# A change to a kernel

A Trainium2 kernel in Tile. Each change is traced through the code before it is run; then its result is given, and at the end why.

## The inputs

From the reference program:

~~~python
D_MODEL = 1024
BATCH = 1
SEQ = 512
DEPTH = 1
DEC_BATCH = 8
DEC_SEQ = 16
PAST_LEN = 1024
CHUNK = 64
N_MEM = 256
EPS = 1e-6
A_HEADS = 8
A_HEAD_DIM = 64
A_WIDTH = A_HEADS * A_HEAD_DIM
A_PAST_CHUNKS = 8
A_WINDOW = A_PAST_CHUNKS * CHUNK
A_BAND = A_WINDOW + CHUNK
A_MAX_REL = 128
A_N_REL = 2 * A_MAX_REL + 1
B_HEADS = 4
B_HEAD_DIM = 128
B_WIDTH = B_HEADS * B_HEAD_DIM
B_CONV = 4
C_HEADS = 16
C_HEAD_DIM = 64
C_INNER = C_HEADS * C_HEAD_DIM
C_GROUPS = 2
C_STATE = 128
C_XBC = C_INNER + 2 * C_GROUPS * C_STATE
C_CONV = 4
X_HEADS = 4
X_HEAD_DIM = D_MODEL // X_HEADS
D_FF = 2816
F_CONV = 3
IN_SPLITS = (3 * A_WIDTH, 3 * B_WIDTH, B_HEADS, B_HEADS, B_WIDTH, C_INNER, C_XBC, C_HEADS, 3 * D_MODEL)
N_IN = 3 * A_WIDTH + 3 * B_WIDTH + 2 * B_HEADS + B_WIDTH + C_INNER + C_XBC + C_HEADS + 3 * D_MODEL
kernel_name = 'hybrid_chunk_stream_encoder_step'
~~~

The reference program's inputs, by name, type and shape:

~~~text
x_prompt: float32 [1, 512, 1024]
x_sample: float32 [8, 16, 1024]
cache_attn_k: float32 [1, 8, 512, 8, 64]
cache_attn_v: float32 [1, 8, 512, 8, 64]
state_b_conv: float32 [1, 8, 3, 1536]
state_b_rec: float32 [1, 8, 4, 128, 128]
state_c_conv: float32 [1, 8, 3, 1536]
state_c_ssm: float32 [1, 8, 16, 64, 128]
state_ffn_conv: float32 [1, 8, 2, 2816]
cache_mem_k: float32 [1, 8, 256, 4, 256]
cache_mem_v: float32 [1, 8, 256, 4, 256]
mem_prompt: float32 [1, 256, 1024]
norm_mix: float32 [1, 1024]
w_in: float32 [1, 1024, 9240]
a_rel_bias: float32 [1, 257, 8]
b_conv_w: float32 [1, 4, 1536]
b_a_log: float32 [1, 4]
b_dt_bias: float32 [1, 4]
b_norm: float32 [1, 128]
c_conv_w: float32 [1, 4, 1536]
c_conv_b: float32 [1, 1536]
c_dt_bias: float32 [1, 16]
c_a_log: float32 [1, 16]
c_d: float32 [1, 16]
c_norm: float32 [1, 1024]
w_br_a: float32 [1, 512, 1024]
w_br_b: float32 [1, 512, 1024]
w_br_c: float32 [1, 1024, 1024]
w_out: float32 [1, 1024, 1024]
norm_x: float32 [1, 1024]
norm_mem: float32 [1, 1024]
wx_q: float32 [1, 1024, 1024]
wx_k: float32 [1, 1024, 1024]
wx_v: float32 [1, 1024, 1024]
wx_o: float32 [1, 1024, 1024]
norm_ffn: float32 [1, 1024]
w_up: float32 [1, 1024, 5632]
f_conv_w: float32 [1, 3, 2816]
f_conv_b: float32 [1, 2816]
w_down: float32 [1, 2816, 1024]
norm_final: float32 [1024]
~~~

## The kernel

This version passes the check below. Parts that the changes do not touch are left out, as marked.

~~~python
from contextlib import ExitStack
import concourse.bass as bass
import concourse.tile as tile
from concourse import mybir
from concourse.masks import make_identity
F32 = mybir.dt.float32
F32R = mybir.dt.float32r
I32 = mybir.dt.int32
AF = mybir.ActivationFunctionType
ALU = mybir.AluOpType
AX = mybir.AxisListType
PSUM = bass.MemoryType.PSUM
DRAM = bass.MemoryType.DRAM
P = 128
D = 1024
NK = 8
NT = 5
TOK = 640
HALF = 320
FF = 2816
NFF = 22
EPS = 1e-6
NEG = -3.0e38
FA, FS, FB, FC, FP, FX = 0.3, 0.85, 1.0, 1.8, 1.2, 0.5
NGA, NGB, NGC = 5, 2, 5
FN, FR = 2.5, 1.8
FBS, FCP, FCS = 1.2, 1.5, 1.5
NWS = 1
LS, LC, LX = 3, 3, 3
SEQ = (0, 1, 2, 4, 3)
LQ = 1
SKA = 3
MAGIC = float(0x5F3759DF)
NU = 41
NQ = 16
NW = 6
NS = 18
class Enc:
    def __init__(self, ctx, tc, I, O):
        self.tc, self.nc, self.I, self.O = tc, tc.nc, I, O
        e = ctx.enter_context
        self.cst = e(tc.tile_pool(name="cst", bufs=1))
        self.xp4 = e(tc.tile_pool(name="xp4", bufs=4))
        self.up = e(tc.tile_pool(name="up", bufs=NU))
        self.wp = e(tc.tile_pool(name="wp", bufs=NW))
        self.qp = e(tc.tile_pool(name="qp", bufs=NQ))
        self.xpp = e(tc.tile_pool(name="xpp", bufs=2))
        self.sm = e(tc.tile_pool(name="sm", bufs=NS))
        self.ps = e(tc.tile_pool(name="ps", bufs=2, space=PSUM))
        self.dr = e(tc.tile_pool(name="dr", bufs=1, space=DRAM))
        self.n = 0
        self.units, self.posts, self.ended, self.done, self.credit = [], [], [], set(), 0.0
    def nm(self, s):
        self.n += 1
        return f"{s}{self.n}"
    def U(self, s, dt=F32, shape=(P, TOK)):
        return self.up.tile(list(shape), dt, name=self.nm(s), tag="U")
    def Q(self, s):
        return self.qp.tile([P, P], F32, name=self.nm(s), tag="Q")
    def SM(self, s, shape, dt=F32):
        return self.sm.tile(list(shape), dt, name=self.nm(s), tag="sm")
    def C(self, s, shape, dt=F32):
        return self.cst.tile(list(shape), dt, name=s, tag=s)
    def PD(self, s):
        return self.ps.tile([P, 2, 512], F32, name=self.nm(s), tag="D", bufs=2)
    def PP(self, s):
        return self.ps.tile([P, 512], F32, name=self.nm(s), tag="P", bufs=4)
    def add(self, name, gen, after=()):
        self.units.append((name, gen, set(after)))
    def tick(self):
        self.posts = [p for p in self.posts if next(p[1], self) is not self]
        for name in [n for n in self.ended if all(p[0] != n for p in self.posts)]:
            self.ended.remove(name)
            self.done.add(name)
    def post(self, gen):
        if gen is not None and next(gen, self) is not self:
            self.posts.append((self.units[0][0] if self.units else None, gen))
    def step(self):
        if not self.units or not self.units[0][2] <= self.done:
            return None
        name, gen, _ = self.units[0]
        for us in gen:
            return us
        self.units.pop(0)
        if any(p[0] == name for p in self.posts):
            self.ended.append(name)
        else:
            self.done.add(name)
        return 0.0
    def pump(self, us):
        self.credit += us
        while self.credit > 0:
            c = self.step()
            if c is None:
                self.credit = 0.0
                break
            self.credit -= c
    def need(self, *names):
        for name in names:
            while name not in self.done:
                if self.step() is None:
                    assert name in self.ended, name
                    self.tick()
    def drive(self, gen, k=1.0):
        for us in gen:
            self.pump(us * k)
# ... lines 107 to 120 left out
    def fmj(self, wk, X, post, m=P, c=0, nm="fm", split=False):
# ... lines 122 to 124 left out
        X = X() if callable(X) else X
# ... lines 126 to 141 left out
        def part(pair, ps, ks):
            for j, t in enumerate(pair):
                for k in ks:
                    wh, wl = wk[k]
                    xh, xl = X[k]
                    s = slice((t - t0) * P, (t - t0 + 1) * P)
                    for p, (a, b) in enumerate(((xh, wh), (xl, wh), (xh, wl))):
                        self.mm(ps[:, j, :256], a[:, s], b,
                                start=(k == 0 and p == 0), stop=(k == n - 1 and p == 2))
                    if k % 2:
                        yield 0.64
# ... lines 153 to 167 left out
    def load2(self, out, in_):
        self.nc.sync.dma_start(out, in_)
    def mm(self, out, lhsT, rhs, start=True, stop=True):
        self.nc.tensor.matmul(out, lhsT=lhsT, rhs=rhs, start=start, stop=stop)
    def tr(self, out, in_):
        b = in_.base_partition() if callable(in_.base_partition) else in_.base_partition
        k = in_.shape[0]
        self.nc.tensor.transpose(out, in_, self.ident[b:b + k, b:b + k])
    def tt(self, out, a, b, op, eng=None):
        return (eng or self.nc.vector).tensor_tensor(out, a, b, op=op)
    def stt(self, out, a, s, b, op0, op1):
        self.nc.vector.scalar_tensor_tensor(out, a, s, b, op0=op0, op1=op1)
    def act(self, out, in_, f=AF.Copy, **kw):
        self.nc.scalar.activation(out, in_, f, **kw)
    def load(self, out, in_):
        return self.nc.sync.dma_start(out, in_)
    def store(self, out, in_):
        self.nc.scalar.dma_start(out, in_)
    def split(self, h, l, x, eng=None):
        self.act(h, x)
        self.tt(l, x, h.bitcast(F32), ALU.subtract, eng)
    def rsqrt(self, v_in, scale, eps, post=1.0):
        nc, n = self.nc, v_in.shape[1]
        v = self.SM("v", [P, n])
        yi = self.SM("yi", [P, n], I32)
        t = self.SM("t", [P, n])
        nc.vector.tensor_scalar(v, v_in, scale, eps, op0=ALU.mult, op1=ALU.add)
# ... lines 195 to 205 left out
        return y
    def sumsq(self, x, acc):
        n = x.shape[1]
        junk = self.Q("junk") if n <= P else self.U("junk", shape=(P, n))
        self.act(junk[:, :n], x, AF.Square, accum_out=acc)
    def weights(self, w, c0, width, k0, nk, engs=None, loose=False):
        per = 8 * P // width
        out = []
        for a in range(0, nk, per):
            n = min(per, nk - a)
            out += self.split_w(self.raw(w, c0, width, k0 + a, n), n, width, engs, loose)
        return out
    def raw(self, w, c0, width, k0, n):
        raw = self.wp.tile([P, 8 * P // width, width], F32, name=self.nm("raw"), tag="raw", bufs=2)
        src = w[k0 * P:(k0 + n) * P, c0:c0 + width]
        self.last_raw = self.load(raw[:, :n, :], src.rearrange("(k p) c -> p k c", p=P))
        return raw
    def split_w(self, raw, n, width, engs=None, loose=False):
        out = []
        half = raw.shape[1] // 2
        for b in range(0, n, half):
            m = min(half, n - b)
            h, l = ((self.U("w" + a, F32R, (P, half, width)) if loose else
                     self.wp.tile([P, half, width], F32R, name=self.nm("w" + a), tag="w" + a)) for a in "hl")
# ... lines 230 to 237 left out
    def ones(self, name):
        t = self.C(name, [P, P])
        self.nc.gpsimd.memset(t, 1.0)
        return t
    def keep(self, t, pattern, base, cm):
        v = t
        if len(pattern) == 2:
            v = t.rearrange("p (a b) -> p a b", b=pattern[1][1])
        self.nc.gpsimd.affine_select(out=v, in_=v, pattern=pattern, compare_op=ALU.is_ge, fill=0.0,
                                     base=base, channel_multiplier=cm)
    def block(self, t, b):
        self.keep(t, [[-b, P // b], [0, b]], 0, 1)
        self.keep(t, [[b, P // b], [0, b]], b - 1, -1)
# ... lines 251 to 292 left out
    def loads(self):
        I = self.I
# ... lines 295 to 323 left out
    def params(self):
        nc = self.nc
        self.vec = []
        for j, n in enumerate(self.nrows):
            ps = self.PP("vps")
            self.tr(ps[:, :n], self.rows.pop(0)[:n, :])
            o = self.C(f"vec{j}", [P, n])
            self.act(o, ps[:, :n], scale=0.5)
            self.vec.append(o)
        self.nega = self.C("nega", [P, 20])
        self.act(self.nega, self.hp[:, 20:40], AF.Exp)
        nc.vector.tensor_single_scalar(self.nega, self.nega, -1.0, op=ALU.mult)
    def vc(self, name, i):
        j, r = self.vcol[name]
        return self.vec[j][:, r + i:r + i + 1]
    def conv_states(self):
        self.cstate = {}
        while self.cs:
            key, nf, rows, f0, n, t = self.cs.pop(0)
            if f0 == 0:
                self.cstate[key] = self.C(f"st_{key}", [P, nf, rows])
            ps = self.PP("csp")
            for j in range(n):
                self.tr(ps[:, j * rows:(j + 1) * rows], t[:rows, j * P:(j + 1) * P])
            self.act(self.cstate[key][:, f0:f0 + n, :], ps[:, :n * rows].rearrange("p (a b) -> p a b", b=rows))
    def rel_table(self):
        self.relt = self.dr.tile([P, 8, 384], F32, name="relt")
        t = self.U("rel", shape=(8, 384))
        self.load(t[:, 127:384], self.I["a_rel_rev"])
        self.nc.vector.tensor_copy(t[:, 0:127], t[:, 127:128].broadcast_to([8, 127]))
        self.store(self.relt.rearrange("q h c -> h q c"), t.unsqueeze(1).broadcast_to([8, P, 384]))
    def rel_ap(self, h, nq, c0, n):
        return bass.AP(tensor=self.relt.tensor, offset=self.relt.offset + h * 384 + 127 + c0,
                       ap=[[8 * 384 - 1, nq], [1, n]])
    def grow(self, g):
        out = []
        for j in range(2):
            t = self.U("grow", shape=(P, 512))
            self.load(t, g[j * 512:(j + 1) * 512].partition_broadcast(P))
            out.append(t)
        return out
    def XT(self, nm):
        t = [[self.xp4.tile([P, 4, TOK], F32R, name=self.nm(nm + a), tag="X", bufs=4) for _ in range(2)] for a in "hl"]
        return t, [(t[0][k // 4][:, k % 4, :], t[1][k // 4][:, k % 4, :]) for k in range(NK)]
    def token_norm(self, xs):
        nc, n = self.nc, len(xs)
        ss = self.SM("ss", [P, 2, n])
        for i, x in enumerate(xs):
            for j in range(2):
                self.sumsq(x[j][:, :512], ss[:, j, i:i + 1])
        return self.inv_rms(ss)
    def inv_rms(self, ss):
# ... lines 376 to 389 left out
        for _ in range(3):
            self.tt(t, y, w, ALU.mult)
            self.tt(t, t, y, ALU.mult)
            self.stt(y, t, 1.5, y, ALU.add, ALU.mult)
        return y
    def norm_tile(self, x, r, g):
        for j in range(2):
            xn = self.U("xn", shape=(P, 512))
            self.stt(xn, x[j][:, :512], r, g[j], ALU.mult, ALU.mult)
            ps = self.PP("nps")
            for i in range(4):
                self.tr(ps[:, i * P:(i + 1) * P], xn[:, i * P:(i + 1) * P])
            yield j, ps.rearrange("p (a b) -> p a b", b=P)
    def norm_T(self, x, gain, to, groups=((0, 1), (2, 3), (4,))):
        (H, L), _ = to
        r = None
        for tiles, nxt in zip(groups, groups[1:] + (None,)):
            r = r or self.token_norm([x[t] for t in tiles])
            yield FR
            rn = self.token_norm([x[t] for t in nxt]) if nxt else None
            for i, t in enumerate(tiles):
                s = slice(t * P, (t + 1) * P)
                for j, ps in self.norm_tile(x[t], r[:, i:i + 1], gain):
                    self.act(H[j][:, :, s], ps)
                    self.tt(L[j][:, :, s], ps, H[j][:, :, s].bitcast(F32), ALU.subtract)
                    yield FR
            r = rn
    def load_x(self, t):
        src = self.I["x_prompt"][0, t * P:(t + 1) * P] if t < 4 else \
            self.I["x_sample"].rearrange("b s d -> (b s) d")
        out = []
        for j in range(2):
            x = self.U("x", shape=(P, 512))
            self.load(x, src[:, j * 512:(j + 1) * 512])
            out.append(x)
        return out
    def conv(self, ps, key, f, hist, taps, bias, lt):
        nc = self.nc
        step = hist + 16
        base = hist + 512
        xp = self.xpp.tile([P, 688], F32, name=self.nm("xp"), tag="xp")
        nc.gpsimd.memset(xp[:, :hist], 0.0)
        smp = xp[:, base:base + 8 * step].rearrange("p (b c) -> p b c", c=step)
        nc.vector.tensor_copy(smp[:, :, :hist], self.cstate[key][:, f, :].rearrange("p (b c) -> p b c", c=hist))
        self.act(xp[:, hist:hist + HALF], ps[:, 0, :HALF])
        self.act(xp[:, hist + HALF:base], ps[:, 1, :192])
        self.act(smp[:, :, hist:], ps[:, 1, 192:HALF].rearrange("p (b c) -> p b c", c=16))
        t, i, nb = lt
        nc.gpsimd.tensor_copy(t[:, i * hist:(i + 1) * hist], xp[:, 512:512 + hist])
        nc.gpsimd.tensor_copy(
            t[:, (nb + 8 * i) * hist:(nb + 8 * i + 8) * hist].rearrange("p (b c) -> p b c", c=hist),
            xp[:, 512 + step:512 + 9 * step].rearrange("p (b c) -> p b c", c=step)[:, :, :hist])
        n = base + 8 * step - hist
        acc = self.xpp.tile([P, 688], F32, name=self.nm("xc"), tag="xc")
        if bias is None:
            nc.vector.tensor_scalar(acc[:, :n], xp[:, :n], taps[0], None, op0=ALU.mult)
        else:
            nc.vector.tensor_scalar(acc[:, :n], xp[:, :n], taps[0], bias, op0=ALU.mult, op1=ALU.add)
        for i in range(1, hist + 1):
            self.stt(acc[:, :n], xp[:, i:i + n], taps[i], acc[:, :n], ALU.mult, ALU.add)
        return acc[:, :512], acc[:, base:base + 8 * step].rearrange("p (b c) -> p b c", c=step)[:, :, :16]
    def silu_conv(self, ps, key, f, hist, taps, bias, lt, nm):
        ap, as_ = self.conv(ps, key, f, hist, taps, bias, lt)
        o = self.U(nm)
        os = o[:, 512:].rearrange("p (b c) -> p b c", c=16)
        self.act(o[:, :512], ap, AF.Tanh)
        self.act(os, as_, AF.Tanh)
        self.stt(o[:, :512], o[:, :512], 1.0, ap, ALU.add, ALU.mult)
        self.stt(os, os, 1.0, as_, ALU.add, ALU.mult)
        return o
    def store_conv(self, lt, cols, hist, op, os):
        t, _, nb = lt
        pt = self.PP("cst")
        n = 9 * hist * nb
        (self.tr if n > 64 else lambda o, x: self.mm(o, x, self.ident))(pt[:n, :P], t[:, :n])
        o = self.Q("cso")
        self.act(o[:n, :], pt[:n, :P])
        s = os[0].rearrange("b i c -> (b i) c")
        for i, c in enumerate(cols):
            self.store(op[0, 0, :, c:c + P], o[i * hist:(i + 1) * hist, :])
            self.store(s[:, c:c + P], o[(nb + 8 * i) * hist:(nb + 8 * i + 8) * hist, :])
    def decays(self, X):
        nc = self.nc
        w = self.I["w_in"][0]
        raw = self.wp.tile([P, 8, 32], F32, name="rawd", tag="raw", bufs=2)
# ... lines 475 to 487 left out
        self.tick()
        sb = self.U("dsb")
        self.act(sb.rearrange("p (a b) -> p a b", a=2), ps[:, :, :HALF])
        self.post(self.decays_post(sb))
    def decays_post(self, sb):
        nc = self.nc
        yield
        raw_ = self.Q("draw")[:, :5 * 24].rearrange("p (a b) -> p a b", b=24)
        p1, p2 = self.tr5(lambda t: sb[:, t * P:(t + 1) * P])
        for o, p in ((raw_[:, 0:4, :], p1), (raw_[:, 4:5, :], p2[:, :P])):
            nc.vector.tensor_reduce(o, p.rearrange("p (t j c) -> p t c j", j=4, c=32)[:, :, 0:24, :], axis=AX.X, op=ALU.add)
        self.beta = self.C("beta", [P, NT, 4])
        self.act(self.beta, raw_[:, :, 0:4], AF.Tanh, scale=0.5)
        nc.vector.tensor_scalar(self.beta, self.beta, 0.5, 0.5, op0=ALU.mult, op1=ALU.add)
        x = self.Q("spx")[:, :5 * 20].rearrange("p (a b) -> p a b", b=20)
        bc = self.hp[:, 0:20].unsqueeze(1).broadcast_to([P, NT, 20])
        self.tt(x, raw_[:, :, 4:24], bc, ALU.add)
        e = self.Q("spe")[:, :5 * 20].rearrange("p (a b) -> p a b", b=20)
        self.stt(e, x, -1.0, x, ALU.mult, ALU.max)
        self.act(e, e, AF.Exp, scale=-1.0)
        s = self.Q("sps")[:, :5 * 20].rearrange("p (a b) -> p a b", b=20)
        nc.vector.tensor_single_scalar(s, e, 2.0, op=ALU.add)
# ... lines 510 to 515 left out
        for k in range(7, 0, -1):
            self.stt(p, p, 1.0 / (2 * k + 1), s2, ALU.add, ALU.mult)
        self.stt(p, p, 1.0, s, ALU.add, ALU.mult)
        nc.vector.tensor_single_scalar(x, x, 0.0, op=ALU.max)
        self.sp = self.C("sp", [P, NT, 20])
        self.stt(self.sp, p, 2.0, x, ALU.mult, ALU.add)
        self.g = self.C("g", [P, NT, 20])
        self.tt(self.g, self.sp, self.nega.unsqueeze(1).broadcast_to([P, NT, 20]), ALU.mult)
        yield
        yield
        pc = self.PP("pcum")
        gp = self.g[:, 0:4, :].rearrange("p a b -> p (a b)")
        gs = self.g[:, 4, :]
        self.mm(pc[:, 0:80], self.mi, gp)
        self.mm(pc[:, 80:100], self.mi_s, gs)
        self.mm(pc[:, 100:180], self.ms, gp)
        self.mm(pc[:, 180:200], self.ms_s, gs)
        self.mm(pc[:, 200:280], self.one, gp)
        gb = self.C("gb", [P, 8, 4])
        self.tt(gb, self.blkc.unsqueeze(2).broadcast_to([P, 8, 4]),
                gs[:, 0:4].unsqueeze(1).broadcast_to([P, 8, 4]), ALU.mult)
        self.mm(pc[:, 280:312], self.one, gb.rearrange("p a b -> p (a b)"))
        ex = self.C("dex", [P, 312])
        self.act(ex, pc[:, :312], AF.Exp)
        self.gc = self.C("gc", [P, NT, 20])
        nc.vector.tensor_copy(self.gc, pc[:, 0:100].rearrange("p (a b) -> p a b", b=20))
        self.egc = ex[:, 0:100].rearrange("p (a b) -> p a b", b=20)
        self.erem = ex[:, 100:200].rearrange("p (a b) -> p a b", b=20)
        self.etot = ex[:, 200:280].rearrange("p (a b) -> p a b", b=20)
        self.etot_s = ex[:, 280:312].rearrange("p (a b) -> p a b", b=4)
        self.negc = self.C("negc", [P, NT, 4])
        nc.vector.tensor_single_scalar(self.negc, self.egc[:, :, 0:4], -1.0, op=ALU.mult)
        self.kdsc = self.C("kdsc", [P, NT, 4])
        self.tt(self.kdsc, self.erem[:, :, 0:4], self.beta, ALU.mult)
        self.dt = self.sp[:, :, 4:20]
        yield
        p1 = self.PP("gct")
        self.tr(p1[:20 * NT, :P], self.gc.rearrange("p a b -> p (a b)"))
        self.act(sb[:20 * NT, :P], p1[:20 * NT, :P])
        self.gcd = self.dr.tile([NT, 20, P], F32, name="gcd")
        self.store(self.gcd.rearrange("t h c -> (t h) c"), sb[:20 * NT, :P])
    def decay(self, out, t, h, eng=None):
        c = self.gc[:, t, h:h + 1]
        (eng or self.nc.vector).tensor_scalar(out, out, c, c, op0=ALU.min, op1=ALU.subtract)
    def tr5(self, src, cols=None):
        p1, p2 = self.PP("t5a"), self.PP("t5b")
        for t in range(4):
            self.tr(p1[:, t * P:(t + 1) * P], src(t))
        self.tr(p2[:, :P], src(4))
        return p1, p2
    def gdn_dense(self, h, X):
        nc = self.nc
        w = self.I["w_in"][0]
        bc3 = lambda ap, n: ap.unsqueeze(2).broadcast_to([P, n, P])
        r5 = lambda t: t.rearrange("p (a b) -> p a b", b=P)
        res = self.RB[h] = {}
        lt = self.Q("lt")
        def post(kind):
            f = kind * 4 + h
            def run(ps):
                c = self.silu_conv(ps, "b", f, 3, [self.vc("bcw", i * 12 + f) for i in range(4)], None,
                                   (lt, kind, 3), "bc")
# ... lines 578 to 595 left out
                if kind == 0:
                    r = self.rsqrt(ss, 1.0, EPS)
                    sc = res["sc"] = self.SM("bsc", [P, 5, NT])
                    rq, rk = r[:, :NT], r[:, NT:]
                    self.stt(sc[:, 0, :], ss[:, NT:], EPS, rk, ALU.add, ALU.mult)
                    self.tt(sc[:, 1, :], rk, rk, ALU.mult)
                    self.tt(sc[:, 2, :], sc[:, 1, :], self.kdsc[:, :, h], ALU.mult)
                    self.tt(sc[:, 1, :], sc[:, 1, :], self.beta[:, :, h], ALU.mult)
                    nc.vector.tensor_single_scalar(sc[:, 3, :], rq, P ** -0.5, op=ALU.mult)
                    self.stt(sc[:, 4, :], rq, 1.0 / P ** 2, rq, ALU.mult, ALU.mult)
                if kind < 2:
                    return
                self.store_conv((lt, 0, 3), [j * 512 + h * P for j in range(3)], 3,
                                self.O["b_conv_prompt"], self.O["b_conv_sample"])
                sc = res["sc"]
                self.tt(r5(res["kd"]), r5(res["kd"]), bc3(sc[:, 2, :], NT), ALU.mult, nc.gpsimd)
                o = res["v"] = self.U("btm")
                self.tt(r5(o[:, :512]), r5(p1), bc3(sc[:, 0, 0:4], 4), ALU.mult)
                nc.vector.tensor_scalar(o[:, 512:], p2[:, :P], sc[:, 0, 4:5], None, op0=ALU.mult)
            return run
        def gate(ps):
            gs = self.U("gs")
            gv = gs.rearrange("p (a b) -> p a b", a=2)
            self.act(gv, ps[:, :, :HALF], AF.Tanh, scale=0.5)
            self.stt(gv, gv, 1.0, ps[:, :, :HALF], ALU.add, ALU.mult)
            res["gs"] = gs
        for kind in (1, 0, 2):
            f = kind * 4 + h
            yield from self.fmj(lambda: self.weights(w, 1536 + f * P, P, 0, NK), X, post(kind), nm="bps")
        yield from self.fmj(lambda: self.weights(w, 3080 + h * P, P, 0, NK), X, gate, nm="gps")
    def gdn_solve(self, h):
        nc = self.nc
        R = self.RB[h]
        gp = nc.vector
        r5 = lambda t: t.rearrange("p (a b) -> p a b", b=P)
        b4 = lambda m: m.unsqueeze(1).broadcast_to([P, 4, P])
        b5 = lambda m: m.unsqueeze(1).broadcast_to([P, NT, P])
        kT, qT, kqs = R["k"], R["q"], R["kqs"]
        qS = kqs[:, :, 1, :]
        t5 = lambda x, t: x[:, t * P:(t + 1) * P]
        kx = lambda t: t5(kT, t)
        qx = lambda t: t5(qT, t) if t < 4 else qS
        db = self.U("db")
        self.load(r5(db), self.gcd[:, h, :].partition_broadcast(P))
        yield FBS
        for t in range(NT):
            self.decay(t5(db, t), t, h)
        self.act(db, db, AF.Exp)
        yield FBS
        self.tt(r5(db), r5(db), R["sc"][:, 1, :].unsqueeze(2).broadcast_to([P, NT, P]), ALU.mult, gp)
        ai = self.U("ai")
        self.tt(r5(ai[:, :512]), r5(db[:, :512]), b4(self.mi), ALU.mult, gp)
        self.tt(ai[:, 512:], db[:, 512:], self.mi_s, ALU.mult, gp)
        def pair(lf, rf):
            p1, p2 = self.PP("pa"), self.PP("pb")
            for t in range(4):
                self.mm(t5(p1, t), lf(t), rf(t))
            self.mm(p2[:, :P], lf(4), rf(4))
            return p1, p2
        um = self.U("um")
        p1, p2 = pair(kx, kx)
        yield FBS
        self.tt(um[:, :512], p1, db[:, :512], ALU.mult)
        self.tt(um[:, 512:], p2[:, :P], db[:, 512:], ALU.mult)
        mt = ai
        p1, p2 = pair(kx, qx)
        yield FBS
        self.tt(mt[:, :512], p1, ai[:, :512], ALU.mult)
        self.tt(mt[:, 512:], p2[:, :P], ai[:, 512:], ALU.mult)
        dn = lambda m, n: m.unsqueeze(1).broadcast_to([P, n, 32])
        pk = self.U("pk", shape=(P, 4, NT, 32))
        Y, L, E, F = (pk[:, i] for i in range(4))
        for b in range(4):
            r = slice(32 * b, 32 * b + 32)
            (nc.vector.tensor_copy if b % 2 else self.act)(Y[r], r5(um)[r, :, 32 * b:32 * b + 32])
        nc.vector.transpose(L.rearrange("p a b -> p (a b)"), Y.rearrange("p a b -> p (a b)"))
        self.tt(E, Y, dn(self.lvl[0], NT), ALU.mult)
        self.tt(E, E, dn(self.idc, NT), ALU.add)
        Lf = self.U("L", shape=(P, 512))
        p1 = self.PP("t5a")
        for t in range(4):
            self.tr(t5(p1, t), t5(um, t))
        self.act(Lf, p1)
        def blocks(lf, rf, n):
            p = self.PP("pl")[:, :n * 32].rearrange("p (a b) -> p a b", b=32)
            for t in range(n):
                for b in range(4):
                    r = slice(32 * b, 32 * b + 32)
                    self.mm(p[r, t, :], lf[r, t, :], rf[r, t, :])
            return p
        yield FBS
        for i in range(1, 5):
            n = NT if i < 4 else 4
            nc.vector.transpose(F[:, :n].rearrange("p a b -> p (a b)"), E[:, :n].rearrange("p a b -> p (a b)"))
            self.tt(Y[:, :n], blocks(L, E, n), dn(self.lvl[i], n), ALU.mult)
            yield FBS / 2
            self.tt(E[:, :n], E[:, :n], blocks(F, Y, n), ALU.subtract)
            yield FBS / 2
        Ef = um
        self.tt(Ef.rearrange("p (t b c) -> p t b c", b=4, c=32), E.unsqueeze(2).broadcast_to([P, NT, 4, 32]),
                self.blk32.rearrange("p (b c) -> p b c", c=32).unsqueeze(1).broadcast_to([P, NT, 4, 32]), ALU.mult, gp)
        nc.vector.transpose(F[:, :4].rearrange("p a b -> p (a b)"), E[:, :4].rearrange("p a b -> p (a b)"))
        for n in (32, 64):
            w = lambda x: x.rearrange("p (t c) -> p t c", c=n)
            if n == 64:
                pt = self.PP("t5a")
                for t in range(4):
                    self.tr(t5(pt, t), t5(Ef, t))
                F = self.U("F", shape=(64, 4, 64))
                self.act(F, r5(pt)[:64, :, :64])
                Y = self.U("Y", shape=(64, 4, 64))
            tops = range(0, P, 2 * n)
# ... lines 708 to 712 left out
            for c in tops:
                (nc.vector.tensor_copy if c else self.act)(Y[c:c + n, :4], p1[c:c + n])
            yield FBS
            p1 = w(self.PP("pl")[:, :4 * n])
            for c in tops:
# ... lines 718 to 726 left out
        E = Ef
        R["E"], R["mt"] = E, mt
    def gdn_run(self, h):
        nc, I, O = self.nc, self.I, self.O
        gp = nc.vector
        r5 = lambda t: t.rearrange("p (a b) -> p a b", b=P)
        R = self.RB[h]
        E, mt, kT, qT, kqs, kd, v = (R[i] for i in ("E", "mt", "k", "q", "kqs", "kd", "v"))
        t5 = lambda x, t: x[:, t * P:(t + 1) * P]
        kx = lambda t: t5(kT, t)
        qx = lambda t: t5(qT, t)
        sb = [self.U("sb", shape=(P, 4, P)) for _ in range(2)]
# ... lines 739 to 742 left out
        for t in range(NT):
# ... lines 744 to 787 left out
            else:
                for j in range(2):
# ... lines 790 to 792 left out
                    self.tt(wm, wt.unsqueeze(1).broadcast_to([P, 4, P]),
                            self.blkc[:, 4 * j:4 * j + 4].unsqueeze(2).broadcast_to([P, 4, P]), ALU.mult, gp)
                    pu = self.PP("pu")
                    self.mm(pu, t5(kd, 4), wm.rearrange("p a b -> p (a b)"))
                    self.tt(sb[j], sb[j], pu.rearrange("p (a b) -> p a b", b=P), ALU.add)
                    self.store(O["b_rec_sample"][0, 4 * j:4 * j + 4, h].rearrange("b k v -> k b v"), sb[j])
            yield FB
        ss = self.SM("oss", [P, NT])
        for t in range(NT):
            self.sumsq(t5(o, t), ss[:, t:t + 1])
        sc = R["sc"]
        self.tt(ss, ss, sc[:, 4, :], ALU.mult)
        r = self.rsqrt(ss, 1.0, EPS)
        self.tt(r, r, sc[:, 3, :], ALU.mult)
        yield FB
        self.tt(r5(o), r5(o), r.unsqueeze(2).broadcast_to([P, NT, P]), ALU.mult, gp)
        p1, p2 = self.tr5(lambda t: t5(o, t))
        y = self.U("y")
        bn = self.vc("bn", 0)
        self.stt(y[:, :512], p1, bn, R["gs"][:, :512], ALU.mult, ALU.mult)
        self.stt(y[:, 512:], p2[:, :P], bn, R["gs"][:, 512:], ALU.mult, ALU.mult)
        self.YB[h] = y
    def ssd_dense(self, g, X):
# ... lines 816 to 839 left out
    def ssd_pre(self, g, t):
        nc = self.nc
        R = self.RC[g]
        B, Cc = R["B"], R["C"]
        t5 = lambda x, t: x[:, t * P:(t + 1) * P]
        r64 = lambda t: t.rearrange("p (a b) -> p a b", b=64)
        r128 = lambda t: t.rearrange("p (a b) -> p a b", b=P)
        h0 = 8 * g
        b64 = lambda a: a.unsqueeze(2).broadcast_to([P, 8, 64])
        smp = t == 4
        mi = self.mi_s if smp else self.mi
        gp = self.nc.gpsimd
        S = R[t] = {}
        mts = S["mts"] = []
        for q in range(2):
            dx = self.U("dx", shape=(P, 4, P))
            self.load(dx, self.gcd[t, 4 + h0 + 4 * q:8 + h0 + 4 * q, :].partition_broadcast(P))
            mts.append(dx)
        pcb = self.PP("pcb")
        self.mm(pcb[:, :P], t5(B, t), t5(Cc, t))
        cbm = self.Q("cbm")
        self.tt(cbm, pcb[:, :P], mi, ALU.mult)
        px = self.PP("px")
        for i in range(4):
            self.tr(t5(px, i), t5(R["xs"][i], t))
        y = S["y"] = self.U("yc", shape=(P, 512))
        self.act(y, px)
        yield FCP
        for q, dx in enumerate(mts):
            for i in range(4):
                self.decay(dx[:, i, :], t, 4 + h0 + 4 * q + i)
            self.act(dx, dx, AF.Exp)
        xdt = S["xdt"] = self.U("xdt", shape=(P, 512))
        self.tt(r64(xdt), r64(y), b64(self.dt[:, t, h0:h0 + 8]), ALU.mult)
        self.tt(r64(y), r64(y), b64(self.hp[:, 40 + h0:48 + h0]), ALU.mult, gp)
        xd = S["xd"] = self.U("xd", shape=(P, 512))
        self.tt(r64(xd), r64(xdt), b64(self.erem[:, t, 4 + h0:12 + h0]), ALU.mult, gp)
        yield FCP
        for q, dx in enumerate(mts):
            self.tt(dx, dx, cbm.unsqueeze(1).broadcast_to([P, 4, P]), ALU.mult, nc.vector)
        if smp:
            xh, xl = self.U("xdh", F32R, (P, 512)), self.U("xdl", F32R, (P, 512))
            self.split(xh, xl, xd, gp)
            b3 = self.U("b3", F32R, (96, 4, P))
            pb = self.PP("pb3")
            for r in range(0, 96, 32):
                for q in range(4):
                    self.mm(pb[r:r + 32, q * P:(q + 1) * P], B[:, 512 + 32 * q:544 + 32 * q], self.ident)
            pbv = pb.rearrange("p (a b) -> p a b", b=P)
            self.act(b3, pbv[:96])
            self.tt(b3[32:64], pbv[32:64], b3[32:64].bitcast(F32), ALU.subtract)
            yield FCP
            xs, bs = S["xs"], S["bs"] = [], []
            for q in range(4):
                xs.append(self.U("xs3", F32R, (96, 512)))
                for r, x in ((0, xh), (32, xh), (64, xl)):
                    self.store(xs[q][r:r + 32, :].bitcast(F32), x[32 * q:32 * q + 32, :].bitcast(F32))
            for i in range(2):
                bs.append(self.U("bs3", F32R, (96, 2, 2, P)))
                self.tt(bs[i], b3[:, 2 * i:2 * i + 2, :].bitcast(F32).unsqueeze(2).broadcast_to([96, 2, 2, P]),
                        self.par[:96, :].unsqueeze(1).unsqueeze(3).broadcast_to([96, 2, 2, P]), ALU.mult, gp)
        yield FCP
    def ssd_run(self, g, t):
        nc, O = self.nc, self.O
        gp = nc.vector
        R = self.RC[g]
        S, Cc, Bt = R[t], R["C"], R["Bt"]
        t5 = lambda x, t: x[:, t * P:(t + 1) * P]
        r64 = lambda t: t.rearrange("p (a b) -> p a b", b=64)
        r128 = lambda t: t.rearrange("p (a b) -> p a b", b=P)
        h0 = 8 * g
        b64 = lambda a: a.unsqueeze(2).broadcast_to([P, 8, 64])
        y, xd, xdt, mts = S["y"], S["xd"], S["xdt"], S["mts"]
        py = self.PP("py")
        for i in range(8):
            self.mm(py[:, i * 64:(i + 1) * 64], mts[i // 4][:, i % 4, :], xdt[:, i * 64:(i + 1) * 64])
        self.tt(y, y, py, ALU.add)
        yield FC
        eg = self.egc[:, t, 4 + h0:12 + h0]
        if t == 4:
            yield from self.ssd_sample(g, Cc, S["xs"], S["bs"], y, eg)
        else:
            hst = R.get("h")
            if t > 0:
                po = self.PP("pyo")
                self.mm(po, t5(Cc, t), hst)
                yo = self.U("yo", shape=(P, 512))
                self.tt(r64(yo), r64(po), b64(eg), ALU.mult)
                self.tt(y, y, yo, ALU.add, nc.gpsimd)
            pst = self.PP("pst")
            self.mm(pst, t5(Bt, t), xd)
            hn = self.U("hst", shape=(P, 512))
            if t == 0:
                self.act(hn, pst)
            else:
                self.tt(r64(hn), r64(hst), b64(self.etot[:, t, 4 + h0:12 + h0]), ALU.mult, gp)
                self.tt(hn, hn, pst, ALU.add)
            R["h"] = hn
            yield FC
        if t == 3:
            pf = self.PP("pf")
            for i in range(4):
                self.tr(t5(pf, i), t5(R["h"], i))
            hf = self.U("hf", shape=(P, 512))
            self.act(hf, pf)
            self.store(O["c_ssm_prompt"][0, 0, h0:h0 + 8].rearrange("(i a) p n -> (a p) i n", a=2), r128(hf))
        self.ys[g][t] = y
    def ssd_sample(self, g, Cc, xs, bs, y, eg):
        nc, I, O = self.nc, self.I, self.O
        gp = nc.vector
        h0 = 8 * g
        r64 = lambda t: t.rearrange("p (a b) -> p a b", b=64)
        b64 = lambda a: a.unsqueeze(2).broadcast_to([P, 8, 64])
        ep = self.PP("ep")
        gr = self.U("gr", shape=(P, 8, 64))
# ... lines 955 to 966 left out
        def fetch(q):
            scs.append([self.U("sc", shape=(P, 4, P)) for _ in range(2)])
            for j in range(2):
                self.load2(scs[-1][j], src[:, 2 * q + j])
# ... lines 971 to 1011 left out
            def cb(pair, ps):
                n = len(pair)
                zt = self.U("zt", shape=(P, 2, 256))
                self.act(zt[:, :n, :], ps[:, :n, :256], AF.Tanh, scale=0.5)
                self.stt(zt[:, :n, :], zt[:, :n, :], 1.0, ps[:, :n, :256], ALU.add, ALU.mult)
                for j, t in enumerate(pair):
                    yv = ys[t][:, q * 256:(q + 1) * 256]
                    self.tt(yv, yv, zt[:, j, :], ALU.mult)
                    self.act(zt[:, j, :], yv, AF.Square, accum_out=self.css[:, 2 * g + q, t:t + 1])
# ... lines 1021 to 1047 left out
    def gates(self, X, gcol, tgs, mts):
        w = self.I["w_in"][0]
        for mt in mts:
            def run(ps):
                tg = tgs[mt] = self.U("tg")
                self.act(tg.rearrange("p (a b) -> p a b", a=2), ps[:, :, :HALF], AF.Tanh, scale=0.5)
            yield from self.fmj(lambda: self.weights(w, gcol + mt * P, P, 0, NK), X, run, nm="gps")
    def branch(self, X, Y, wbr, gcol, tgs, first):
        ahead = max(len(tgs), 1)
        yield from self.gates(X, gcol, tgs, range(len(tgs), ahead))
        Y = Y()
# ... lines 1059 to 1061 left out
            def run(ps):
                tg = tgs.pop(mt)
                tv = tg.rearrange("p (a b) -> p a b", a=2)
                self.stt(tv, tv, 1.0, ps[:, :, :HALF], ALU.add, ALU.mult)
                if first:
                    self.m.append(tg)
                else:
                    self.tt(self.m[mt], self.m[mt], tg, ALU.add)
# ... lines 1070 to 1076 left out
    def halves(self, ys):
        out = []
        for y in ys:
            h, l = self.U("yh", F32R), self.U("yl", F32R)
            self.split(h, l, y)
            out.append((h, l))
        return out
    def attn_v(self, X, wks):
        O = self.O
        V = self.V = [self.U("V", shape=(P, 512)) for _ in range(NT)]
        for pair in ((0, 1), (2, 3), (4,)):
            for c in range(2):
                def cb(pair, ps):
                    for j, t in enumerate(pair):
                        self.act(V[t][:, c * 256:(c + 1) * 256], ps[:, j, :256])
                yield from self.tmj(lambda: wks[c], X, cb, tiles=pair)
            for t in pair:
                self.store(O["attn_v_prompt"][0, 0].rearrange("s h d -> s (h d)")[t * P:(t + 1) * P] if t < 4 else
                           O["attn_v_sample"][0].rearrange("b s h d -> (b s) (h d)"), V[t])
# ... lines 1096 to 1126 left out
    def softmax(self, e, n, negm, mask=None):
        nc = self.nc
        ss = self.SM("esum", [P, 1])
        self.act(e, e, AF.Exp, bias=negm, accum_out=ss)
        rs = self.SM("ers", [P, 1])
        nc.vector.reciprocal(rs, ss)
        nc.vector.tensor_scalar(e, e, rs, None, op0=ALU.mult)
    def prompt_bias(self, p):
        nc = self.nc
        out = []
        for h in range(2):
            b = self.U("bias", shape=(P, 512))
            self.load(b[:, 256:], self.rel_ap(2 * p + h, P, 0, 256))
            nc.gpsimd.tensor_copy(b[:, 0:256], b[:, 256:257].broadcast_to([P, 256]))
            nc.vector.memset(b[0:64, 448:512], NEG)
            out.append(b)
        return out
    def attn_prompt(self):
        nc = self.nc
        V = self.V
# ... lines 1147 to 1180 left out
        bias, pend = {0: self.bias0}, []
# ... lines 1182 to 1286 left out
    def add_proj(self, w, X, x, k0=0, nk=NK, nm="ap", tiles=range(NT), t0=0, engs=None, cols=range(4), last=None,
                 late=False):
        for c in cols:
            def cb(pair, ps):
                for j, t in enumerate(pair):
                    xv = x[t][c // 2][:, (c % 2) * 256:(c % 2) * 256 + 256]
                    self.tt(xv, xv, ps[:, j, :256], ALU.add)
            wk = self.weights(w, c * 256, 256, k0, nk, engs)
            yield from self.tmj(lambda: wk, X, cb, tiles=tiles, nm=nm, t0=t0, late=late and c == cols[0])
            if last:
                yield from self.tmj(lambda: wk, last, cb, tiles=(4,), nm=nm, t0=4)
            del wk
    def mem_norm(self):
        g = self.grow(self.I["norm_mem"][0])
        T = [[self.U("mT" + a, F32R, (P, 2, 256)) for _ in range(4)] for a in "hl"]
# ... lines 1302 to 1315 left out
    def mem_kv(self):
        I, O = self.I, self.O
        res = []
        for name, w in (("mem_k_prompt", I["wx_k"][0]), ("mem_v_prompt", I["wx_v"][0])):
            T = [[self.U("mkv", shape=(P, 512)) for _ in range(2)] for _ in range(2)]
# ... lines 1321 to 1323 left out
                def cb(pair, ps):
                    for j, t in enumerate(pair):
                        self.act(T[t][c // 2][:, (c % 2) * 256:(c % 2) * 256 + 256], ps[:, j, :256])
                        if c % 2:
                            x = T[t][c // 2]
                            self.store(dst[t * P:(t + 1) * P, (c // 2) * 512:(c // 2 + 1) * 512], x)
                            if name == "mem_v_prompt":
                                T[t][c // 2] = [self.U("mv", F32R, (P, 512)) for _ in range(2)]
                                self.split(*T[t][c // 2], x, self.nc.gpsimd)
# ... lines 1333 to 1335 left out
            if len(res) == 1:
                K = T
# ... lines 1338 to 1394 left out
    def cross_sample(self, b, q, OX, S):
# ... lines 1396 to 1401 left out
        R = {}
        def fetch(b):
            K = S["K", b] = []
            for kt in range(2):
                k = [self.U("xck", shape=(P, 512)) for _ in range(2)]
                for i in range(2):
                    self.load2(k[i], ck[b, kt][:, i * 512:(i + 1) * 512])
                K.append(k)
        def scores():
            if b == 0:
                fetch(0)
            K = S["K", b]
# ... lines 1414 to 1480 left out
    def ffn(self, x, X):
        I, O = self.I, self.O
        wu, wd = I["w_up"][0], I["w_down"][0]
        lt = None
        for f0, n in ((0, 8), (8, 8), (16, 6)):
            H = []
# ... lines 1487 to 1491 left out
                def gate(ps, f=f, lt=lt, nb=nb, s=s):
                    s.append(self.silu_conv(ps, "f", f, 2, [self.vc("fcw", i * NFF + f) for i in range(3)],
                                            self.vc("fcb", f), (lt, f % 4, nb), "fs"))
                    yield
                    if f % 4 == nb - 1:
                        self.store_conv((lt, 0, nb), [(f - f % 4 + i) * P for i in range(nb)], 2,
                                        O["ffn_conv_prompt"], O["ffn_conv_sample"])
                def up(ps, s=s):
                    t = s[0]
                    sv = t.rearrange("p (a b) -> p a b", a=2)
                    self.tt(sv, sv, ps[:, :, :HALF], ALU.mult)
                    h, l = self.U("hh", F32R), self.U("hl", F32R)
                    self.split(h, l, t)
                    H.append((h, l))
# ... lines 1506 to 1523 left out
                def cb(pair, ps):
                    for j, t in enumerate(pair):
                        xv = x[t][1][:, c * 256:(c + 1) * 256]
                        self.tt(xv, xv, ps[:, j, :256], ALU.add)
                        self.sumsq(xv, ss[:, 1 + c, t:t + 1])
# ... lines 1529 to 1536 left out
    def run(self):
        I = self.I
# ... lines 1539 to 1547 left out
        X = self.XT("xT")
# ... lines 1549 to 1554 left out
        X = X[1]
# ... lines 1556 to 1615 left out
        Y = []
# ... lines 1617 to 1619 left out
        M = []
# ... lines 1621 to 1631 left out
        _, X = to
        self.need("MK")
        q, qs = [], []
        def q_dense(f):
            def run(ps):
                h, l = self.U("xqh", F32R), self.U("xql", F32R)
                hv, lv = (t.rearrange("p (a b) -> p a b", a=2) for t in (h, l))
                if f % 4 == 0:
                    qs.append(self.U("xqs", shape=(P, 4, P)))
                self.act(hv, ps[:, :, :HALF], scale=0.0625)
                self.act(qs[-1][:, f % 4, :], ps[:, 1, HALF - P:HALF], scale=0.0625)
                self.stt(lv, ps[:, :, :HALF], 0.0625, hv.bitcast(F32), ALU.mult, ALU.subtract)
                q.append((h, l))
            yield from self.fmj(lambda: self.weights(I["wx_q"][0], f * P, P, 0, NK), X, run, nm="qps")
        for f in range(NK):
            self.add(f"q{f}", q_dense(f))
        _, OX = self.XT("ox")
        OS = [[self.U("os" + a, F32R, (P, 4, P)) for _ in range(2)] for a in "hl"]
        OS = [(OS[0][k // 4][:, k % 4, :], OS[1][k // 4][:, k % 4, :]) for k in range(NK)]
        S = {}
# ... lines 1652 to 1674 left out
        _, X = to
# ... lines 1676 to 1679 left out
_INS = ['x_prompt', 'x_sample', 'cache_attn_k', 'cache_attn_v', 'state_b_conv', 'state_b_rec', 'state_c_conv',
# ... lines 1681 to 1684 left out
_OUTS = [
# ... lines 1686 to 1696 left out
def build(tc, I, O):
    with ExitStack() as ctx:
        Enc(ctx, tc, I, O).run()
def kernel(**inputs):
# ... lines 1701 to 1709 left out
    for name in _INS:
        a = _np.ascontiguousarray(inputs[name])
        arrays[f"in_{name}_dram"] = a
        I[name] = nc.dram_tensor(f"in_{name}_dram", a.shape, _mybir.dt.from_np(a.dtype), kind="ExternalInput").ap()
    for i, (name, shape) in enumerate(_OUTS):
        O[name] = nc.dram_tensor(f"out_{i}_dram", shape, F32, kind="ExternalOutput").ap()
# ... lines 1716 to 1720 left out
~~~

## The check

Each version is built for the chip and then run in the instruction-level simulator with its race detector on. The run must end, and the outputs must be finite and agree with the reference within bounds. A version can fail by a data race, a semaphore race, a deadlock, NaN or inf, wrong values, a read of memory that it has not written, or a refusal by the build. The simulator fills memory that was never written with NaN and refuses most reads of bytes that still belong to an earlier tile. Tile gives a tile its slot at its first write; tiles of one tag take their slots in the order in which the code first writes them, while other ready work may be reordered; a deadlock over slots is found when the kernel is built.

## Change 1, to the kernel above

~~~diff
--- before.py
+++ after.py
@@ -24,7 +24,7 @@
 FA, FS, FB, FC, FP, FX = 0.3, 0.85, 1.0, 1.8, 1.2, 0.5
 NGA, NGB, NGC = 5, 2, 5
 FN, FR = 2.5, 1.8
-FBS, FCP, FCS = 1.2, 1.5, 1.5
+FBS, FCP, FCS = 1.2, 1.2, 1.5
 NWS = 1
 LS, LC, LX = 3, 3, 3
 SEQ = (0, 1, 2, 4, 3)
@@ -537,8 +537,8 @@
         self.mm(pc[:, 280:312], self.one, gb.rearrange("p a b -> p (a b)"))
         ex = self.C("dex", [P, 312])
         self.act(ex, pc[:, :312], AF.Exp)
-        self.gc = self.C("gc", [P, NT, 20])
-        nc.vector.tensor_copy(self.gc, pc[:, 0:100].rearrange("p (a b) -> p a b", b=20))
+        self.ngc = self.C("ngc", [P, NT, 20])
+        nc.vector.tensor_single_scalar(self.ngc, pc[:, 0:100].rearrange("p (a b) -> p a b", b=20), -1.0, op=ALU.mult)
         self.egc = ex[:, 0:100].rearrange("p (a b) -> p a b", b=20)
         self.erem = ex[:, 100:200].rearrange("p (a b) -> p a b", b=20)
         self.etot = ex[:, 200:280].rearrange("p (a b) -> p a b", b=20)
@@ -550,13 +550,12 @@
         self.dt = self.sp[:, :, 4:20]
         yield
         p1 = self.PP("gct")
-        self.tr(p1[:20 * NT, :P], self.gc.rearrange("p a b -> p (a b)"))
-        self.act(sb[:20 * NT, :P], p1[:20 * NT, :P])
+        self.tr(p1[:20 * NT, :P], self.ngc.rearrange("p a b -> p (a b)"))
+        self.act(sb[:20 * NT, :P], p1[:20 * NT, :P], scale=-1.0)
         self.gcd = self.dr.tile([NT, 20, P], F32, name="gcd")
         self.store(self.gcd.rearrange("t h c -> (t h) c"), sb[:20 * NT, :P])
-    def decay(self, out, t, h, eng=None):
-        c = self.gc[:, t, h:h + 1]
-        (eng or self.nc.vector).tensor_scalar(out, out, c, c, op0=ALU.min, op1=ALU.subtract)
+    def decay(self, out, t, h):
+        self.act(out, out, AF.Exp, bias=self.ngc[:, t, h:h + 1])
     def tr5(self, src, cols=None):
         p1, p2 = self.PP("t5a"), self.PP("t5b")
         for t in range(4):
@@ -640,9 +639,8 @@
         yield FBS
         for t in range(NT):
             self.decay(t5(db, t), t, h)
-        self.act(db, db, AF.Exp)
         yield FBS
-        self.tt(r5(db), r5(db), R["sc"][:, 1, :].unsqueeze(2).broadcast_to([P, NT, P]), ALU.mult, gp)
+        self.stt(r5(db), r5(db), 1.0, R["sc"][:, 1, :].unsqueeze(2).broadcast_to([P, NT, P]), ALU.min, ALU.mult)
         ai = self.U("ai")
         self.tt(r5(ai[:, :512]), r5(db[:, :512]), b4(self.mi), ALU.mult, gp)
         self.tt(ai[:, 512:], db[:, 512:], self.mi_s, ALU.mult, gp)
@@ -868,7 +866,6 @@
         for q, dx in enumerate(mts):
             for i in range(4):
                 self.decay(dx[:, i, :], t, 4 + h0 + 4 * q + i)
-            self.act(dx, dx, AF.Exp)
         xdt = S["xdt"] = self.U("xdt", shape=(P, 512))
         self.tt(r64(xdt), r64(y), b64(self.dt[:, t, h0:h0 + 8]), ALU.mult)
         self.tt(r64(y), r64(y), b64(self.hp[:, 40 + h0:48 + h0]), ALU.mult, gp)
@@ -876,7 +873,7 @@
         self.tt(r64(xd), r64(xdt), b64(self.erem[:, t, 4 + h0:12 + h0]), ALU.mult, gp)
         yield FCP
         for q, dx in enumerate(mts):
-            self.tt(dx, dx, cbm.unsqueeze(1).broadcast_to([P, 4, P]), ALU.mult, nc.vector)
+            self.stt(dx, dx, 1.0, cbm.unsqueeze(1).broadcast_to([P, 4, P]), ALU.min, ALU.mult)
         if smp:
             xh, xl = self.U("xdh", F32R, (P, 512)), self.U("xdl", F32R, (P, 512))
             self.split(xh, xl, xd, gp)
~~~

### Trace

1. The diff, hunk by hunk.
- Hunk 1: `FCP` goes from 1.5 to 1.2. It is the credit that `ssd_pre` yields, so it alters how queued units interleave at trace time, and with it the allocation order of tags U, Q and P.
- Hunk 2: constant `gc` [128,5,20] becomes `ngc`, same shape, written by VectorE as `pc[:, 0:100] * -1`.
- Hunk 3: the transpose reads `ngc`; the copy from `p1` into `sb` gets `scale=-1.0`; `decay` becomes one ScalarE `Exp` with a pointer bias.
- Hunk 4: `gdn_solve` drops the whole-tile Exp on `db`; the multiply by `sc[:,1,:]` becomes `stt(min 1.0, mult)`.
- Hunk 5: `ssd_pre` drops the Exp on `dx`.
- Hunk 6: the multiply by `cbm` becomes `stt(min 1.0, mult)`.

2. `ngc` and `gcd`. The new instruction has one PSUM input, fp32, and an SBUF output, which is legal on VectorE. It writes all 100 columns before `self.tr(p1[:20 * NT, :P], self.ngc...)` reads them. The transpose gives -gc and the copy with scale -1 restores gc exactly, so `gcd` holds the same values as before. A Copy with an immediate scale already appears in `params` (`scale=0.5`) and computes func(scale*in+bias). The ScalarE read of `pc[:, :312]` and the VectorE read of `pc` share a bank; Tile serializes same-bank pairs of two engines within a tile. The printed uses of `self.gc` are all replaced. Whether a left-out part still names `self.gc` cannot be seen.

3. The arithmetic, old against new. With p the partition and c the column, `db[p, t, c] = gc[c]` through `partition_broadcast`, and the scalar is `gc[p]`. Old: `min(gc[c], gc[p]) - gc[p] <= 0`, then Exp, always in [0, 1]. New: `exp(gc[c] - gc[p])`, then `min(., 1.0)`. Exp is monotone, so in exact arithmetic min(exp(x), 1) = exp(min(x, 0)). The two differ only in what `db` and `dx` hold between the activation and the `stt`. Can the exponent be large and positive there?

4. Sign of the exponent. `nega = -exp(hp[:, 20:40])` is negative and `sp` is a softplus, so `g = sp * nega <= 0`. `pc[:, 0:80] = mi.T @ gp`, and `mi` also masks `cbm` and `ai`, so it is the triangular inclusive mask and gc is a running sum that falls along the tokens. For c earlier than p, gc[c] - gc[p] is the sum of |g| over tokens c+1..p, which is positive. These are the masked entries, and the old `min` kept them at exponent 0.

5. Size of the exponent. fp32 exp overflows above about 88.7. The extent of `mi` is set in `masks`, which is left out. For prompt tiles the state is carried once per tile with `etot` from `self.one @ gp`, a sum over all 128 tokens, so the span is up to 127 steps. Overflow needs a mean |g| above 88.7/127 = 0.70 per token for one head.
- `gdn_solve`: heads 0..3, t = 0..3.
- `ssd_pre`: g=0, q=0, i=0 gives column 4; g=0, q=1, i=3 gives 11; g=1, q=1, i=3 gives 4+8+4+3 = 19. All are within 20.
- t = 4 uses `mi_s`. With 16-token sequences the spread is at most 15 steps, so overflow there is much harder.
The values of the log-rates and dt biases come from `setup_inputs`, which is not printed. |g| is exp(A_log) times softplus(projection + bias). Across 20 heads and 4 tiles, a rate near 8 needs a softplus mean of only 0.09, and a rate near 1 needs 0.70, which is softplus(0) = 0.69. Overflow in at least one head is therefore likely, though not proven. An element beyond 88.7 has no finite fp32 result. The Trainium skill, "ScalarE activation tables: per-element evaluation and per-set limits", says that inputs above the high threshold take a saturation cubic; it gives no value for exp there. An fp32 exp in the simulator would write +inf.

6. Does the clamp contain it? Follow one element with db = +inf. `min(inf, 1.0) = 1.0`, times `sc[p, 1, t]`, is finite and equals the old value exp(0) * sc. For `dx`, min gives 1.0, times `cbm[p, c] = 0` on masked entries, gives 0. No inf*0 forms, because op0 runs before op1. Readers between the two instructions: in `gdn_solve` only a `yield` separates them; `ai` and `um` read `db` after the `stt`. In `ssd_pre`, `xdt`, `y` and `xd` do not touch `dx`, and `ssd_run` reads `mts` later, after `ssd_pre` has traced the clamp. The outputs thus stay finite and equal to the old ones up to rounding. The inf does sit in SBUF tiles `db` and `dx` as the written result of an activation and as an input of the `stt`. Failure E covers an inf on the way as well as in an output.

7. Legality of new operands. The bias `ngc[:, t, h:h+1]` is a [128,1] fp32 SBUF pointer, written before `gcd` is stored, and `gcd` precedes every load of `db` or `dx`. The Trainium skill, "ScalarE: Activation LUTs", allows per-partition pointer biases, applied before the lookup. The in-place slices are [128,128]. The `stt` operands are 3-D: [128,5,128] with a step-0 last dim, and [128,4,128] with a step-0 middle dim. Both SBUF inputs start at partition 0, so the different-quadrant hang condition does not hold. Both run on VectorE, where the old `tt` ran.

8. Ordering. Removed: five VectorE tensor_scalar ops and one Exp per GDN head, eight and two per SSD tile. The chain is now DMA load, ScalarE slices, VectorE `stt`; each link is a tile dependency for which Tile emits the semaphore. No manual wait is removed. Exp and Tanh share one table set, so no new set appears. Space is unchanged.

9. `FCP`. Each `ssd_pre` yields three times for t < 4 (3.6 instead of 4.5) and four times for t = 4 (4.8 instead of 6.0). Fewer dense steps are pumped during it. That shifts how many U tiles (41 slots) and P tiles (4 slots) are live together. `pcb` and `px` are consumed before the first yield, and `pb` before its yield, so `ssd_pre` holds no PSUM slot across a pump. `cbm` (Q, 16 slots) lives across two yields, now with fewer foreign allocations between. The interleaving is decided in `run` and `weave`, which are left out, so a slot deadlock can be neither shown nor excluded.

10. Weighing. No fault is certain on every schedule. A build deadlock from `FCP` would come first, but nothing printed points to it. The unclamped Exp of steps 4 and 5 is the concrete new hazard: over a 128-token span it likely overflows for some head and writes inf into `db` or `dx`. The `ALU.min` with 1.0 removes it before any output, so a pass remains possible if the decays are mild or only outputs are tested. The forecast is an inf on the way, at the new activation.

Verdict before the run: it produces NaN or inf (chance of passing: 42 in 100).

### Result

The version produced NaN or inf.

~~~text
NonfiniteError: dt.float32@dx1718_9132_set+384:[[512, 128], [1, 128]]_acted has 2 nonfinite elements, 0.01220703125%
~~~

## Trying a fix

Step 5's overflow: in `dx1718`, offset 384 with extent 128 is slice `i = 3`, and 2 of 128*128 elements, 0.01220703125%, are nonfinite at the new Exp. The exponent must be bounded before it; one wide `max` per tile keeps `decay` on ScalarE. `db` has the same slip.

~~~diff
--- before.py
+++ after.py
@@ -556,5 +556,5 @@
         self.store(self.gcd.rearrange("t h c -> (t h) c"), sb[:20 * NT, :P])
     def decay(self, out, t, h):
-        self.act(out, out, AF.Exp, bias=self.ngc[:, t, h:h + 1])
+        self.act(out, out, AF.Exp, bias=self.ngc[:, t, h:h + 1], scale=-1.0)
     def tr5(self, src, cols=None):
         p1, p2 = self.PP("t5a"), self.PP("t5b")
@@ -638,4 +638,5 @@
         self.load(r5(db), self.gcd[:, h, :].partition_broadcast(P))
         yield FBS
+        self.stt(r5(db), r5(db), -1.0, self.ngc[:, :, h].unsqueeze(2).broadcast_to([P, NT, P]), ALU.mult, ALU.max)
         for t in range(NT):
             self.decay(t5(db, t), t, h)
@@ -865,6 +866,8 @@
         yield FCP
         for q, dx in enumerate(mts):
+            c0 = 4 + h0 + 4 * q
+            self.stt(dx, dx, -1.0, self.ngc[:, t, c0:c0 + 4].unsqueeze(2).broadcast_to([P, 4, P]), ALU.mult, ALU.max)
             for i in range(4):
-                self.decay(dx[:, i, :], t, 4 + h0 + 4 * q + i)
+                self.decay(dx[:, i, :], t, c0 + i)
         xdt = S["xdt"] = self.U("xdt", shape=(P, 512))
         self.tt(r64(xdt), r64(y), b64(self.dt[:, t, h0:h0 + 8]), ALU.mult)
~~~

The tile holds max(-gc[c], -gc[p]) before the Exp, and scale -1.0 with bias -gc[p] gives an exponent of at most 0, so no result overflows. One VectorE instruction per `db` and per `dx` is added, in place, with no new tile, slot or yield. The failing run already passed the build. What stays open is a later fault that the early stop hid; that seems unlikely. Chance of passing: 90 in 100.

The patched version passed the check.

The run bears out the cause: with the exponent bounded before the Exp, in `db` as well as `dx`, the check passes; the patched version was not run on a chip. The patch cures the fault. It gives up part of the change: one VectorE pass per `db` and per `dx` returns. `ALU.min` with 1.0 in the two later `stt` lines is now redundant. No run tested the `db` hunk alone.

## Why change 1 failed

The deciding rule comes from the message: the simulator tests the activation's own result, before the `ALU.min` with 1.0 in the later `stt`. The original kernel was protected by `op0=ALU.min, op1=ALU.subtract` ahead of the Exp.

Likely only the checker objects: by the code, any result of 1 or more, inf included, becomes 1.0 before another reader. The chip case is not run.

The trace in hindsight. Steps 4 and 5 decided it (positive exponent on masked entries, overflow above 88.7), and step 6 rightly counted an inf on the way as a failure.

The runs settle three doubts: the overflow does occur, in `dx`; `FCP` = 1.2 gave no build deadlock, and the patched version, which keeps it, passed; no traced left-out line still named `self.gc`. Overflow in `db` is not shown by the message.

Step 4 inferred `mi` from its uses, with `masks` left out. Step 5 guessed the rates ("near 8", "near 1") and rested "at most 15 steps" on the unseen `mi_s`. If `mi_s` sums within one sequence, that bound holds only for two tokens of the same sequence: with c and p in different sequences, gc[c] - gc[p] is the sum of |g| over up to 16 tokens, less that of at least one token of the other sequence. Step 9 rested on `run` and `weave`. Step 6's finite outputs, with the clamp only after the Exp, are not run.

To carry over. When a change moves a clamp from before an Exp to after it, bound the exponent on the masked entries too and compare it with 88.7. The simulator rejects a non-finite activation result even where a later `min` would remove it.
